# A change to a kernel

A Trainium2 kernel in raw Bass. Each change is traced through the code before it is run; then its result is given, and at the end why.

## The inputs

From the reference program:

~~~python
D_MODEL = 1024
BATCH = 1
SEQ = 512
DEPTH = 1
GRID_W = 64
CTX_LEN = 256
HG_HEADS = 4
HG_DK = 128
HG_DV = 128
HG_KEY = HG_HEADS * HG_DK
HG_VAL = HG_HEADS * HG_DV
HG_CHUNK = 64
ATT_HEADS = 8
ATT_KV_HEADS = 2
ATT_HEAD_DIM = 64
ATT_GROUPS = ATT_HEADS // ATT_KV_HEADS
ATT_Q = ATT_HEADS * ATT_HEAD_DIM
ATT_KV = ATT_KV_HEADS * ATT_HEAD_DIM
Q_BLOCK = 128
ROPE_AXIS_DIM = ATT_HEAD_DIM // 2
ROPE_THETA = 10000.0
N_EXPERTS = 16
EC_CAPACITY_FACTOR = 2
EXPERT_FF = 1024
IN_SPLITS = (HG_KEY, HG_KEY, HG_KEY, HG_VAL, HG_VAL, ATT_Q, ATT_KV, ATT_KV, D_MODEL, D_MODEL)
IN_COLS = 3 * HG_KEY + 2 * HG_VAL + ATT_Q + 2 * ATT_KV + 2 * D_MODEL
N_MOD = 6
NORM_EPS = 1e-6
HEAD_DIM = 64
N_ATTN_HEADS = 8
N_KV_GROUPS = 2
HEADS_PER_GROUP = N_ATTN_HEADS // N_KV_GROUPS
ATTN_WIDTH = N_ATTN_HEADS * HEAD_DIM
CONV_WIDTH = D_MODEL - ATTN_WIDTH
KV_WIDTH = N_KV_GROUPS * HEAD_DIM
N_BRANCH = 3
CMP_BLOCK = 32
CMP_STRIDE = 16
CMP_HIDDEN = 4 * HEAD_DIM
SEL_BLOCK = 64
WINDOW = 512
def setup_inputs(seed=0):
    out = dict(first_inputs(seed))
    for name, value in second_inputs(seed + 1).items():
        if name != "x":
            out[name + "_2"] = value
    return out
def setup_inputs(seed=0):
    import zlib
    import numpy as np
    out = dict(_drawn_inputs(seed))
    spreads = {}
    factors = {'ctx': 4.917,
     'b_mod': 3.23,
     'hg_norm_g': 3.653,
     'q_norm_g': 8.0,
     'k_norm_g': 8.0,
     'g_mix_norm_2': 3.026,
     'g_q_2': 8.0,
     'g_k_2': 8.0,
     'b_cmp1_2': 8.0,
     'b_cmp2_2': 30.916,
     'g_out_2': 4.507,
     'g_ffn_norm_2': 4.195}
    for name, (base, spread) in spreads.items():
        noise = np.random.default_rng([zlib.crc32(name.encode()), seed]).standard_normal(out[name].shape)
        drawn = base * np.exp(spread * noise) if base else spread * noise
        out[name] = __import__('jax').numpy.asarray(drawn.astype(out[name].dtype))
    for name, factor in factors.items():
        out[name] = (out[name] * factor).astype(out[name].dtype)
    return out
~~~

## The kernel

This version passes the check below. Parts that the changes do not touch are left out, as marked.

~~~python
from contextlib import ExitStack
import numpy as np
import concourse.bass as bass
from concourse import mybir
F32 = mybir.dt.float32
F32R = mybir.dt.float32r
U8 = mybir.dt.uint8
U32 = mybir.dt.uint32
ALU = mybir.AluOpType
ACT = mybir.ActivationFunctionType
AX = mybir.AxisListType.X
STAGE = 99
NS = 8
LEVELS = [64, 32, 16, 8, 4, 2, 1]
EPS = 1e-6
class Queue:
    def __init__(self, eng, sem, chain):
        self.eng, self.sem, self.chain, self.n, self.seen = eng, sem, chain, 0, {}
    def wait(self, *tokens):
        for t in tokens:
            if t is not None and self.seen.get(t[0].name, 0) < t[1]:
                self.seen[t[0].name] = t[1]
                self.eng.wait_ge(t[0], t[1])
    def __call__(self, fn, *tokens):
        self.wait(*tokens)
        if self.chain and self.n:
            self.wait((self.sem, self.n))
        fn(self.eng).then_inc(self.sem, 1)
        self.n += 1
        return (self.sem, self.n)
    @property
    def last(self):
        return (self.sem, self.n) if self.n else None
def program(nc, d, out):
    with ExitStack() as ctx:
        def sem(name):
            return ctx.enter_context(nc.semaphore(name))
        class Region:
            def __init__(self, tensor, lo, hi):
                self.tensor, self.at, self.hi = tensor, lo, hi
            def take(self, shape, dt):
                size = mybir.dt.size(dt)
                count = int(np.prod(shape[1:]))
                words = -(-count * size // 4)
                assert self.at + words <= self.hi, (shape, self.at, self.hi)
                a = self.tensor[0:shape[0], self.at:self.at + words]
                self.at += words
                if dt != F32:
                    a = a.bitcast(dt)
                if len(shape) > 2:
                    names = "abcdef"[:len(shape) - 1]
                    a = a.rearrange(f"p ({' '.join(names)}) -> p {' '.join(names)}", **dict(zip(names, shape[1:])))
                return a
        ND = 18552
        keep = ctx.enter_context(nc.sbuf_tensor("keep", [128, 9728], F32))
        KEEP, TOP = 4096, 9728
        def sb(name, shape, dt=F32, at=None):
            if at is None:
                return ctx.enter_context(nc.sbuf_tensor(name, shape, dt))
            if isinstance(at, ExitStack):
                return at.enter_context(nc.sbuf_tensor(name, shape, dt))
            return at.take(shape, dt)
        V = Queue(nc.vector, sem("s_v"), True)
        A = Queue(nc.scalar, sem("s_a"), True)
        G = Queue(nc.gpsimd, sem("s_g"), True)
        PE = Queue(nc.tensor, sem("s_pe"), False)
        SP = Queue(nc.sync, sem("s_sp"), False)
        PS = ctx.enter_context(nc.psum_tensor("PS", [128, 8 * 512], F32))
        released = [None] * 8
        class Banks:
            def __init__(self, lo, hi):
                self.lo, self.hi, self.at = lo, hi, lo
            def take(self, n=1):
                if self.at + n > self.hi:
                    self.at = self.lo
                b = self.at
                self.at = b + n if b + n < self.hi else self.lo
                for i in range(b, b + n):
                    assert released[i] != "held", "bank still held"
                    PE.wait(released[i])
                    released[i] = "held"
                return PS[:, b * 512:(b + n) * 512], (b, n)
            def free(self, key, tok):
                for i in range(key[0], key[0] + key[1]):
                    released[i] = tok
        banks = Banks(0, 8)
        def dma(q, dst, src, s, *tokens):
            q.wait(*tokens)
            q.eng.dma_start(dst, src).then_inc(s, 16)
            return (s, 16)
        ring = sb("ring", [128, NS, 2048])
        slot_sem = [sem(f"s_w{i}") for i in range(NS)]
        def cols(w, a, n):
# ... lines 94 to 101 stand in the diff
        units += [cols(d["w_out"], 0, 512), cols(d["w_out"], 512, 512)]
        for p in range(8):
# ... lines 104 to 116 left out
        class Stream:
            def __init__(self):
                self.loaded, self.got, self.freed = 0, 0, 0
                self.pos, at = [], 0
                for _, k, n in units:
                    self.pos.append(at)
                    at += 1 if k * n <= 2048 and k == 4 else 2
                self.pos.append(at)
                self.count, self.need = [0] * NS, []
                for i in range(len(units)):
                    s = self.pos[i] % NS
                    self.count[s] += 16
                    self.need.append((slot_sem[s], self.count[s]))
            def load(self, tok=None):
                read = self.pos[self.freed]
                while self.loaded < len(units) and self.pos[self.loaded + 1] - NS <= read:
                    i = self.loaded
                    SP.wait(tok)
                    nc.sync.dma_start(self.view(i), units[i][0]).then_inc(self.need[i][0], 16)
# ... lines 136 to 141 left out
            def get(self, *queues):
                i = self.got
                assert i < self.loaded
                for q in queues or (PE,):
                    q.wait(self.need[i])
                self.got += 1
                return self.view(i)
# ... lines 149 to 153 left out
        ones = sb("ones", [128, 128])
        rows = sb("rows", [128, 2, 128])
        colA = sb("colA", [128, 128])
# ... lines 157 to 159 left out
        small = [sem(f"s_c{i}") for i in range(8)]
        s_rows, s_gb = sem("s_rows"), sem("s_gb")
# ... lines 162 to 178 left out
        for i, (name, o) in enumerate((("q_norm_g", 0), ("k_norm_g", 0), ("g_q_2", 0), ("g_k_2", 0), ("g_k_2", 64),
                                       ("g_k_2", 128), ("b_cmp2_2", 0), ("b_cmp2_2", 64))):
            nc.scalar.dma_start(gb[:, i, :], d[name][o:o + 64].partition_broadcast(128)).then_inc(s_gb, 16)
# ... lines 182 to 186 left out
        mrow = sb("mrow", [128, 512])
        sil = sb("sil", [128, 2, 8])
        modc = sb("modc", [128, 48, 2])
        AB = sb("AB", [128, 3, 8])
        hT = sb("hT", [128, 8, 768], at=hctx)
# ... lines 192 to 196 left out
        def transpose(dst, src, k=128):
            return nc.tensor.transpose(dst, src, ident[0:k, 0:k])
        bk, key = banks.take()
        transpose(bk[:, 0:128], rows[:, 0, :])
        tk = PE(lambda e: transpose(bk[:, 128:192], rows[0:64, 1, :], 64))
# ... lines 202 to 205 left out
        SP.wait(t_rows)
        W.load()
        cc = colA[:, 0:16].rearrange("p (s k) -> p s k", s=2)
        tk = A(lambda e: e.activation(sil[:, :, :], cc, ACT.Sigmoid), t_col)
# ... lines 210 to 212 left out
        def modulation(j0, nu):
            PE.wait(t_sil)
            for u in range(nu):
                bk, key = banks.take()
                w = W.get()
                for k in range(8):
                    r = 32 * (k % 4)
                    mm = lambda e: e.matmul(bk[r:r + 2, :], sil[:, :, k], w[:, k, :], start=(k < 4), stop=(k >= 4))
                    tk = PE(mm) if k >= 4 else mm(nc.tensor)
                W.done()
                V.wait(modulation.free)
                for c in range(4):
                    t = V(lambda e: e.tensor_copy(mrow[32 * c:32 * c + 2, :], bk[32 * c:32 * c + 2, :]), tk)
                banks.free(key, t)
                bt, kt_ = banks.take()
                PE.wait(t)
                for j in range(4):
                    modulation.free = PE(lambda e: transpose(bt[:, 128 * j:128 * j + 128], mrow[:, 128 * j:128 * j + 128]))
                o = modc[:, j0 + 4 * u:j0 + 4 * u + 4, :]
                V(lambda e: e.tensor_reduce(o, bt.rearrange("p (j c x) -> p j x c", j=4, c=4)[:, :, 0:2, :], AX, ALU.add),
                  modulation.free)
                banks.free(kt_, V.last)
                t = V(lambda e: e.tensor_tensor(o, o, bmod[:, j0 + 4 * u:j0 + 4 * u + 4].unsqueeze(2)
                                                .broadcast_to([128, 4, 2]), ALU.add))
            return t
        modulation.free = None
# ... lines 239 to 245 left out
        s_x = sem("s_x")
        nc.gpsimd.dma_start(xt[:, 0:2, :], d["ctx"].rearrange("(t p) n -> p t n", p=128)).then_inc(s_x, 16)
# ... lines 248 to 254 left out
        t_mod = modulation(0, 4)
# ... lines 256 to 276 left out
        def proj(dst, pairs):
            m = len(pairs)
            for i, (l, r) in enumerate(pairs):
                f = lambda e, l=l, r=r, i=i: e.matmul(dst, l, r, start=(i == 0), stop=(i == m - 1))
                if i == m - 1:
                    return PE(f)
                f(nc.tensor)
        if STAGE <= 1:
            return finish(nc, ctx, V, A, SP, sem)
# ... lines 286 to 299 left out
        KK = sb("KK", [128, 2, 768], at=hg)
        GG = sb("GG", [128, 2, 768], at=hg)
        LF = sb("LF", [128, 2, 768], at=hg)
# ... lines 303 to 395 left out
        def attention1():
# ... lines 397 to 399 left out
            for n in range(34):
# ... lines 401 to 412 left out
                if 1 <= n < 33:
                    m = n - 1
                    bk, key = banks.take(2)
                    PE.wait(e_done[m])
# ... lines 417 to 423 left out
                if n >= 2:
# ... lines 425 to 428 left out
                    PE.wait(t_pT[m])
# ... lines 430 to 435 left out
                    if h == 7:
                        bt, kt_ = banks.take()
                        PE.wait(t)
                        for j in range(4):
                            mm = lambda e: transpose(bt[:, 128 * j:128 * j + 128], ot[:, i % 2, 128 * j:128 * j + 128])
# ... lines 441 to 456 left out
        V(lambda e: e.tensor_tensor(omlb, lbt[:, 2, :], lbt[:, 3, :], ALU.mult))
# ... lines 458 to 463 stand in the diff
            for hp in range(2):
                for r in range(2):
                    w = W.get()
                    A.wait(V.last, G.last, PE.last)
                    for h in range(2):
# ... lines 469 to 471 left out
                        for dst, sc in ((LF, 1.0), (KK, -1.0)):
                            A(lambda e: e.activation(dst[:, h, 256:768], bk[:, 0:512], ACT.Sigmoid, scale=sc), tk)
                            t = A(lambda e: e.activation(dst[:, h, 0:256], bk[:, 512:768], ACT.Sigmoid, scale=sc))
# ... lines 475 to 480 stand in the diff
                                                    ALU.mult, ALU.add), t)
# ... lines 482 to 484 left out
                    if r == 0:
                        w = W.get()
                        A.wait(V.last, PE.last)
                        for h in range(2):
                            bk, key = banks.take()
                            tk = proj(bk, [(w[:, k, 128 * h:128 * h + 128], hT[:, k, 256:768]) for k in range(8)])
                            t_q = A(lambda e: e.copy(qh[:, h, :], bk), tk)
# ... lines 492 to 497 stand in the diff
                    t_dec = V(lambda e: e.tensor_copy(
# ... lines 499 to 502 left out
                    if r == 0:
                        w = W.get()
                        for i in range(6):
                            bk, key = banks.take()
                            tk = proj(bk[:, 0:256], [(hT[:, k, 128 * i:128 * i + 128], w[:, k, :]) for k in range(8)])
                            t_v = A(lambda e: e.copy(vh[:, i, :], bk[:, 0:256]), tk)
                            banks.free(key, t_v)
# ... lines 510 to 515 stand in the diff
                    T6 = dec[:, :, :].unsqueeze(3).broadcast_to([128, 2, 6, 128])
# ... lines 517 to 655 left out
        banks.hi, banks.at = 6, 0
# ... lines 657 to 662 left out
        t_oatt = t_o = (V.sem, V.n)
        t_hg_pe = PE.last
        t_hg_a = A.last
        banks.hi = 8
# ... lines 667 to 670 left out
        def split(dst, src, *tokens, hi=None):
            t = (hi or A)(lambda e: e.copy(dst[0], src) if (hi or A) is A else e.tensor_copy(dst[0], src), *tokens)
            return V(lambda e: e.tensor_tensor(dst[1], src, dst[0].bitcast(F32), ALU.subtract), t)
        class Parts:
            def __init__(self, tensor):
                self.t, self.n, self.free = tensor, 0, [None, None]
            def put(self, src):
# ... lines 678 to 681 left out
                tok = split(out, src, self.free[i])
                return out, tok, i
        def run(parts, items):
            ahead = []
            for n in range(len(items) + 1):
                if n < len(items):
                    get, free, use = items[n]
                    out, tok, i = parts.put(get())
                    if free:
                        W.done(tok)
                    ahead.append((out, tok, i, use))
                if n:
                    out, tok, i, use = ahead.pop(0)
# ... lines 695 to 709 stand in the diff
            n = 0
            for ncol in slab_cols:
                for j in range(ncol):
                    def get(j=j):
                        if j == 0:
                            state["w"] = W.get(A)
# ... lines 716 to 727 stand in the diff
        hR = sb("hR1", [128, 2, 8, 512], F32R, at=phase)
# ... lines 729 to 731 left out
        r2 = Region(small2, 0, 2048)
        sg = sb("sg", [128, 2, 512], at=r2)
        rn = sb("rn", [128, 512], at=r2)
        tm = sb("tm", [128, 512], at=r2)
        parts = Parts(wR)
# ... lines 737 to 745 stand in the diff
            t = V(lambda e: e.tensor_tensor(tm[:, :], sg[:, s, :], bk, ALU.mult), t)
            banks.free(key, t)
            t = A(lambda e: e.activation(sg[:, s, :], oT[:, h, :], ACT.Square), t)
            bk2, key2 = banks.take()
# ... lines 750 to 753 left out
            V(lambda e: e.reciprocal(rn[:, :], rn[:, :]), t)
            V(lambda e: e.tensor_tensor(rn[:, :], rn[:, :], oT[:, h, :], ALU.mult))
# ... lines 756 to 762 stand in the diff
            items, state = [], {}
# ... lines 764 to 791 left out
        for br in range(2):
            if br == 1:
# ... lines 794 to 808 stand in the diff
        for k in range(8):
            b1, k1 = banks.take()
            for i in range(4):
                mm = lambda e, i=i: transpose(b1[:, 128 * i:128 * i + 128], xk[:, i, 128 * k:128 * k + 128])
                tk = PE(mm) if i == 3 else mm(nc.tensor)
# ... lines 814 to 824 stand in the diff
        dyn = sb("dyn2", [128, ND], at=phase)
        def column_norm(srcT, nk, sq, rinv, tok):
            bk, key = banks.take()
            rel = [None, None]
            for k in range(nk):
                t = A(lambda e: e.activation(sq[:, k % 2, :], srcT[:, k, :], ACT.Square), tok, rel[k % 2])
                f = lambda e: e.matmul(bk, ones[:, :], sq[:, k % 2, :], start=(k == 0), stop=(k == nk - 1))
                rel[k % 2] = PE(f, t)
            t = V(lambda e: e.tensor_scalar(rinv, bk, 1.0 / (128 * nk), EPS, ALU.mult, ALU.add), PE.last)
            banks.free(key, t)
            t = A(lambda e: e.activation(rinv, rinv, ACT.Sqrt), t)
            return V(lambda e: e.reciprocal(rinv, rinv), t)
        if STAGE <= 4:
# ... lines 838 to 853 stand in the diff
        gv = sb("gv", [16, 64], at=moe)
        iu = sb("iu", [16, 64], U32, at=moe)
        ifl = sb("ifl", [16, 64], at=moe)
# ... lines 857 to 877 stand in the diff
                bk, key = banks.take()
                for k in range(4):
                    mm = lambda e, k=k: transpose(bk[:, 128 * k:128 * k + 128],
                                                  h2T[:, 4 * q + k, 128 * i:128 * i + 128])
                    tk = PE(mm) if k == 3 else mm(nc.tensor)
                t_h2k = A(lambda e: e.copy(h2k[:, i, 512 * q:512 * q + 512], bk), tk)
                banks.free(key, t_h2k)
        A.wait(t_h2k)
        nc.scalar.dma_start(h2d.rearrange("(t p) n -> p t n", p=128), h2k[:, :, :]).then_inc(s_h2, 16)
# ... lines 887 to 894 left out
        bk, key = banks.take()
# ... lines 896 to 908 left out
        for e2 in range(2):
            for n, src in enumerate((gv, ifl)):
                nc.scalar.dma_start(gi8[:, n, 64 * e2:64 * e2 + 64], src[e2:16:2, :]).then_inc(s_gi, 16)
        bk, key = banks.take()
        PE.wait((s_gi, 64))
        transpose(bk[:, 0:8], gi8[:, 0, :], 8)
        tk = PE(lambda e: transpose(bk[:, 8:16], gi8[:, 1, :], 8))
# ... lines 916 to 918 left out
        def gather(p, tok):
            G.wait(t_idx, (s_h2, 16), tok)
            nc.gpsimd.indirect_dma_start(xe[:, :], None, h2d, bass.IndirectOffsetOnAxis(ap=idx[:, p:p + 1], axis=0))\
                .then_inc(s_ga, 16)
            return (s_ga, 16 * (p + 1))
        def expert_in(p, ta):
            for q in range(2):
                bk, key = banks.take()
                PE.wait(ta)
                for k in range(4):
                    mm = lambda e, k=k: transpose(bk[:, 128 * k:128 * k + 128],
# ... lines 930 to 937 left out
        def pair_product(stat):
            out = []
            for hf in range(2):
                bk, key = banks.take()
                for kh in range(2):
# ... lines 943 to 948 left out
                            tk = PE(f) if k == 3 else f(nc.tensor)
# ... lines 950 to 955 stand in the diff
            PE.wait(t_xe)
            bg = pair_product(xeT[:, :, p % 2, :])
            t = None
            for hf in range(2):
                bk, key, tk = bg[hf]
# ... lines 961 to 966 stand in the diff
            for hf in range(2):
                bk, key, tk = bu[hf]
# ... lines 969 to 972 left out
                for k in range(4):
                    mm = lambda e: transpose(bt[:, 128 * k:128 * k + 128], hid[:, hf, 128 * k:128 * k + 128])
# ... lines 975 to 977 left out
                banks.free(kt_, t_hT)
# ... lines 979 to 1007 stand in the diff
        held = sb("held", [128, 5216], at=phase)
        rctx = ExitStack()
        hR = sb("hR2", [128, 2, 8, 512], F32R, at=rctx)
        wR = sb("wR2", [128, 2, 2, 1024], F32R, at=rctx)
# ... lines 1012 to 1023 stand in the diff
        ksw = sb("ksw", [128, 4, 256], at=hl)
# ... lines 1025 to 1031 left out
        def token_items(n_cols, c0, evac, first=True):
            items, state = [], {}
            step = 2 if n_cols > 256 else 2
            for kk in range(0, 8, step):
                def get(kk=kk):
                    if first and kk == 0:
                        token_items.w = W.get(A)
                    return token_items.w[:, kk:kk + step, c0:c0 + n_cols]
# ... lines 1040 to 1054 left out
        def raw_items():
            items = []
            for v in range(2):
                def get(v=v):
                    if v == 0:
                        token_items.w = W.get(A)
# ... lines 1061 to 1067 stand in the diff
        def to_ksw(i, bk, key, tk):
            banks.free(key, A(lambda e: e.copy(ksw[:, i, :], bk[:, 0:256]), tk))
# ... lines 1070 to 1118 left out
        b3 = Region(dyn, b2.at, ND - 5216)
# ... lines 1120 to 1123 left out
        s_k2 = sem("s_k2")
# ... lines 1125 to 1130 left out
        s_sh = sem("s_sh")
        A.wait(t_kcv)
        for v in range(2):
            for g in range(2):
                src = kcv[64 * g:64 * g + 64, v, :]
                nc.scalar.dma_start(shA[0:64, 2 * v + g, :], src).then_inc(s_sh, 16)
                nc.scalar.dma_start(shA[64:128, 2 * v + g, 0:511], src[:, 1:512]).then_inc(s_sh, 16)
# ... lines 1138 to 1149 left out
        bk, key = banks.take()
# ... lines 1151 to 1159 left out
        bk, key = banks.take()
# ... lines 1161 to 1194 left out
        for i in range(4):
# ... lines 1196 to 1200 left out
            for j in range(4):
                mm = lambda e: transpose(bk[:, 128 * j:128 * j + 128], tC[:, i % 2, 128 * j:128 * j + 128])
# ... lines 1203 to 1206 left out
        for v, (src_t, gi) in enumerate(((ksw, 4), (kww, 5))):
# ... lines 1208 to 1210 left out
            for i in range(4):
                mm = lambda e: transpose(bk[:, 128 * i:128 * i + 128], src_t[:, i, 0:128])
# ... lines 1213 to 1218 left out
        bk, key = banks.take()
        tk = PE(lambda e: transpose(bk[:, 0:32], kcm[:, 0, :], 32), t)
# ... lines 1221 to 1223 left out
        banks.free(key, t)
        PE.wait(t)
# ... lines 1226 to 1234 stand in the diff
        G.wait(PE.last)
        V.wait(PE.last)
        A.wait(PE.last, V.last)
        rel_p, rel_pT, e_done, t_pT = {}, {}, {}, {}
        its = [(i, h) for i in range(3, -1, -1) for h in range(8)]
        rel_cp, rel_cpT, rel_on, rel_o2 = None, None, None, {}
        def cmp_part(i):
# ... lines 1242 to 1278 left out
            t = A(lambda e: e.copy(o2[:, i % 2, :], bk), tk, rel_o2.get(i + 2))
            banks.free(key, t)
# ... lines 1281 to 1310 stand in the diff
            nonlocal rel_on
            i, h = its[n]
            g, s = h // 4, n % 2
# ... lines 1314 to 1324 stand in the diff
                t = V(lambda e: e.scalar_tensor_tensor(oh, bo[:, 128 * v + 64 * g:128 * v + 64 * g + 64], r2[:, v:v + 1],
                                                       oh, ALU.mult, ALU.add), tk, t_o2)
            banks.free(ko, t)
            if h == 7:
# ... lines 1329 to 1337 left out
                for k in range(4):
                    mm = lambda e: transpose(bt[:, 128 * k:128 * k + 128], o2n[:, 128 * k:128 * k + 128])
                    rel_on = PE(mm) if k == 3 else mm(nc.tensor)
                t = V(lambda e: e.tensor_tensor(mixT[:, 0:4, 128 * i:128 * i + 128],
                                                bt.rearrange("p (k q) -> p k q", k=4),
                                                colA[:, 48:52].unsqueeze(2).broadcast_to([128, 4, 128]), ALU.mult), rel_on)
# ... lines 1344 to 1359 stand in the diff
        phase.close()
# ... lines 1361 to 1363 left out
        hR = sb("hR3", [128, 2, 8, 512], F32R, at=phase)
        wR = sb("wR3", [128, 2, 2, 1024], F32R, at=phase)
        uR = sb("uR3", [128, 2, 2, 4, 512], F32R, at=phase)
# ... lines 1367 to 1385 stand in the diff
                bk, key = banks.take()
                PE.wait(t_x4)
                for k in range(4):
                    mm = lambda e: transpose(bk[:, 128 * k:128 * k + 128], xT[:, 4 * q + k, 128 * i:128 * i + 128])
# ... lines 1390 to 1396 stand in the diff
        def up_items(r):
            def evac(j, bk, key, tk):
                m = tmp[:, j % 4, :]
                t = A(lambda e: e.activation(m, bk, ACT.Relu), tk, t_u.get(("tmp", j % 4)))
# ... lines 1401 to 1407 stand in the diff
                def get(k=k):
                    if k == 0:
                        state["w"] = W.get(A)
                    return state["w"][:, k:k + 1, :]
# ... lines 1412 to 1434 left out
        s_out = sem("s_out")
        SP.wait(t)
        nc.sync.dma_start(out.rearrange("(i p) n -> p i n", p=128),
                          mixT[:, :, :].rearrange("p (i q) n -> p i (q n)", q=2)).then_inc(s_out, 16)
        SP.wait((s_out, 16))
        phase.close()
def finish(nc, ctx, V, A, SP, sem):
    pass
# ... lines 1443 to 1495 left out
~~~

## The check

Each version is built for the chip and then run in the instruction-level simulator with its race detector on. The run must end, and the outputs must be finite and agree with the reference within bounds. A version can fail by a data race, a semaphore race, a deadlock, NaN or inf, wrong values, a read of memory that it has not written, or a refusal by the build. The simulator fills memory that was never written with NaN and refuses most reads of bytes that still belong to an earlier tile.

## Change 1, to the kernel above

~~~diff
--- before.py
+++ after.py
@@ -94,8 +94,9 @@
             return (w[:, a:a + n].rearrange("(k p) n -> p k n", p=128), w.shape[0] // 128, n)
         units = [cols(d["w_mod"], 512 * j, 512) for j in range(4)]
         units += [cols(d["w_in"], 2560, 512), cols(d["w_in"], 3072, 256)]
-        units += [cols(d["w_in"], a + 256 * hp, 256) for hp in range(2) for a in (512, 0, 1536, 1024)]
-        units += [cols(d["w_mod"], 512 * j, 512) for j in range(4, 12)]
+        for n in range(8):
+            units += [cols(d["w_in"], (512, 0, 1536, 1024)[n % 4] + 256 * (n // 4), 256),
+                      cols(d["w_mod"], 2048 + 512 * n, 512)]
         units += [cols(d["w_in"], 2048, 512)]
         for a, wb in ((3328, "w_branch_a"), (4352, "w_branch_b")):
             units += [cols(d[wb], 0, 1024), cols(d["w_in"], a, 512), cols(d["w_in"], a + 512, 512)]
@@ -458,6 +459,7 @@
         V(lambda e: e.memset(reset[:, :], 1))
         V(lambda e: e.memset(reset[:, 0:768:128], 0))
         level_banks = Banks(6, 8)
+        t_mods = []
         def scan():
             t_of = None
             t_y = [None, None]
@@ -475,6 +477,7 @@
                         banks.free(key, t)
                         yield
                     W.done()
+                    modulation(16 + 4 * (4 * hp + 3 * r), 1)
                     for h in range(2):
                         i = 4 * r + 2 * hp + h
                         V(lambda e: e.tensor_scalar(LF[:, h, :], LF[:, h, :], omlb[:, i:i + 1], lb[:, i:i + 1],
@@ -492,6 +495,7 @@
                             banks.free(key, t_q)
                         W.done()
                         yield
+                        modulation(20 + 16 * hp, 1)
                     for h in range(2):
                         t_scan = V(lambda e: e.tensor_tensor_scan(GG[:, h, :], reset[:, :], LF[:, h, :], 0.0,
                                                                   ALU.mult, ALU.add), t)
@@ -510,6 +514,7 @@
                             if i % 3 == 2:
                                 yield
                         W.done()
+                        t_mods.append(modulation(24 + 16 * hp, 1))
                     V.wait(*t_pre, t_q)
                     A.wait(*t_pre)
                     G.wait(*t_pre)
@@ -695,15 +700,17 @@
                     PE.wait(tok)
                     use(out)
                     parts.free[i] = PE.last
-        def products(dst, w, x, ks, first=True, last=True):
+        def products(dst, w, x, ks, first=True, last=True, ready=None):
             m = len(ks)
             for n, k in enumerate(ks):
+                if ready:
+                    PE.wait(ready[k])
                 for j, (a, b) in enumerate(((0, 0), (0, 1), (1, 0))):
                     f = lambda e: e.matmul(dst, w(a, k), x(b, k), start=(first and n == 0 and j == 0),
                                            stop=(last and n == m - 1 and j == 2))
                     tk = PE(f) if n == m - 1 and j == 2 else f(nc.tensor)
             return tk
-        def column_items(slab_cols, nk, xR, evac, held=None):
+        def column_items(slab_cols, nk, xR, evac, ready=None):
             items = []
             state = {}
             total = sum(slab_cols)
@@ -716,12 +723,13 @@
                         return state["w"][:, :, 128 * j:128 * j + 128]
                     def use(out, n=n):
                         bk, key = banks.take()
-                        tk = products(bk, lambda a, k: out[a][:, k, :], lambda b, k: xR[b][:, k, :], range(nk))
+                        tk = products(bk, lambda a, k: out[a][:, k, :], lambda b, k: xR[b][:, k, :], range(nk),
+                                      ready=ready)
                         evac(n, bk, key, tk)
                     items.append((get, j == ncol - 1, use))
                     n += 1
             return items
-        t_mod = modulation(16, 8)
+        t_mod = V.last
         phase.close()
         handover()
         phase = ExitStack()
@@ -737,9 +745,10 @@
         h2 = (hR[:, 0], hR[:, 1])
         a2 = (aR[:, 0], aR[:, 1])
         PE.wait(t_o, t_hg_a)
-        for k in range(8):
-            t_hR = split((hR[:, 0, k], hR[:, 1, k]), hT[:, k, 256:768])
-        PE.wait(t_hR)
+        t_hR = [split((hR[:, 0, k], hR[:, 1, k]), hT[:, k, 256:768]) for k in range(8)]
+        wr = hT[:, 0, 512:640].rearrange("p (k n) -> p k n", k=8)
+        iot = hT[:, 1:3, 512:768]
+        s_wr, s_iot = sem("s_wr"), sem("s_iot")
         def out_gate(h, bk, key, tk):
             s = h % 2
             t = A(lambda e: e.activation(sg[:, s, :], bk, ACT.Sigmoid), tk, V.last)
@@ -756,7 +765,10 @@
             t = V(lambda e: e.scalar_tensor_tensor(tm[:, :], rn[:, :], colA[:, 112 + h:113 + h], tm[:, :],
                                                    ALU.mult, ALU.mult))
             PE.wait(split((aR[:, 0, h], aR[:, 1, h]), tm[:, :], t))
-        run(parts, column_items([4], 8, h2, out_gate))
+        run(parts, column_items([4], 8, h2, out_gate, t_hR))
+        A.wait(t_hR[-1])
+        nc.scalar.dma_start(wr, d["w_router"].rearrange("(k p) n -> p k n", p=128)).then_inc(s_wr, 16)
+        nc.scalar.dma_start(iot, d["k_iota"].rearrange("(a b) -> a b", a=2).partition_broadcast(128)).then_inc(s_iot, 16)
         uT = hT[:, :, 0:512]
         t_sg = {}
         def branch(br):
@@ -794,15 +806,13 @@
                 for k in range(4):
                     t = split((aR[:, 0, k], aR[:, 1, k]), oattT[:, k, :], PE.last)
                 PE.wait(t)
+                xk = sb("xk", [128, 4, 1024], at=Region(keep, 0, KEEP))
+                s_x2 = sem("s_x2")
+                A.wait(t, t_o)
+                nc.scalar.dma_start(xk[:, :, :], d["x"].rearrange("(t p) n -> p t n", p=128)).then_inc(s_x2, 16)
             t_sg.clear()
             run(parts, branch(br))
-        xk = sb("xk", [128, 4, 1024], at=Region(keep, 0, KEEP))
-        s_x2 = sem("s_x2")
-        A.wait(t, t_o, V.last)
-        nc.scalar.dma_start(xk[:, :, :], d["x"].rearrange("(t p) n -> p t n", p=128)).then_inc(s_x2, 16)
-        for k in range(8):
-            t_uR = split((hR[:, 0, k], hR[:, 1, k]), uT[:, k, :], V.last, PE.last)
-        PE.wait(t_uR)
+        t_uR = [split((hR[:, 0, k], hR[:, 1, k]), uT[:, k, :], V.last, PE.last) for k in range(8)]
         top = Region(keep, KEEP, TOP)
         xT = sb("xT", [128, 8, 512], at=top)
         PE.wait((s_x2, 16))
@@ -814,11 +824,44 @@
             t_xT = A(lambda e: e.copy(xT[:, k, :], b1), tk)
             banks.free(k1, t_xT)
         V.wait(t_mod, t_xT)
+        sq = sb("sq", [128, 2, 512], at=top)
+        rinv = sb("rinv", [128, 512], at=top)
+        class Squares:
+            def __init__(self, nk, mats, pool):
+                self.nk, self.mats = nk, mats
+                self.banks = [pool.take() for _ in mats(0)]
+                self.pending, self.rel = None, {}
+            def add(self, k, src, tok):
+                t = A(lambda e: e.activation(sq[:, k % 2, :], src, ACT.Square), tok, self.rel.get(k % 2))
+                self.flush()
+                self.pending = (k, t)
+            def flush(self):
+                if self.pending:
+                    k, t = self.pending
+                    for (bk, key), m in zip(self.banks, self.mats(k)):
+                        self.rel[k % 2] = self.tok = PE(
+                            lambda e: e.matmul(bk, m, sq[:, k % 2, :], start=(k == 0), stop=(k == self.nk - 1)), t)
+                    self.pending = None
+        def one_mat(k):
+            return [ones[:, :]]
+        def root(dst, total):
+            total.flush()
+            bk, key = total.banks[0]
+            t = V(lambda e: e.tensor_scalar(dst, bk, 1.0 / 1024, EPS, ALU.mult, ALU.add), total.tok)
+            banks.free(key, t)
+            t = A(lambda e: e.activation(dst, dst, ACT.Sqrt), t)
+            return V(lambda e: e.reciprocal(dst, dst), t)
+        banks.hi, banks.at = 6, 0
+        total = Squares(8, one_mat, Banks(6, 7))
         def add_y(n, bk, key, tk):
-            banks.free(key, V(lambda e: e.scalar_tensor_tensor(xT[:, n, :], bk, modc[:, 16 + n, 0:1], xT[:, n, :],
-                                                               ALU.mult, ALU.add), tk))
-        run(parts, column_items([4, 4], 8, h2, add_y))
+            t = V(lambda e: e.scalar_tensor_tensor(xT[:, n, :], bk, modc[:, 16 + n, 0:1], xT[:, n, :],
+                                                   ALU.mult, ALU.add), tk)
+            banks.free(key, t)
+            total.add(n, xT[:, n, :], t)
+        run(parts, column_items([4, 4], 8, h2, add_y, t_uR))
         t_x1 = V.last
+        root(rinv[:, :], total)
+        banks.hi = 8
         phase.close()
         handover()
         phase = ExitStack()
@@ -838,16 +881,14 @@
             return finish(nc, ctx, V, A, SP, sem)
         moe, moe2 = Region(dyn, 0, ND), Region(keep, 0, KEEP)
         h2T = hT[:, 0:8, 0:512]
-        sq = sb("sq", [128, 2, 512], at=top)
-        rinv = sb("rinv", [128, 512], at=top)
         xeT = sb("xeT", [128, 8, 2, 128], at=moe)
         h2k = sb("h2k", [128, 4, 1024], at=moe2)
         xe = sb("xe", [128, 1024], at=moe)
-        ye = sb("ye", [128, 8, 1024], at=moe)
+        ye = sb("ye", [128, 2, 1024], at=moe)
+        PT = sb("PT", [128, 2, 512], at=moe)
+        gmat = sb("gmat", [128, 8, 128], at=moe)
         hid = sb("hid", [128, 2, 512], at=moe)
         hidT = sb("hidT", [128, 8, 128], at=moe)
-        wr = sb("wr", [128, 8, 16], at=moe)
-        iot = sb("iot", [128, 512], at=moe)
         lgt = sb("lgt", [128, 4, 16], at=moe)
         lst = sb("lst", [128, 3, 4], at=moe)
         aff = sb("aff", [16, 512], at=moe)
@@ -857,21 +898,29 @@
         gi8 = sb("gi8", [8, 2, 128], at=moe)
         giT = sb("giT", [128, 2, 8], at=moe)
         idx = sb("idx", [128, 8], U32, at=moe)
-        s_wr, s_iot, s_h2, s_gi, s_ga = sem("s_wr"), sem("s_iot"), sem("s_h2"), sem("s_gi"), sem("s_ga")
-        nc.scalar.dma_start(wr[:, :, :], d["w_router"].rearrange("(k p) n -> p k n", p=128)).then_inc(s_wr, 16)
-        nc.scalar.dma_start(iot[:, :], d["k_iota"].partition_broadcast(128)).then_inc(s_iot, 16)
-        column_norm(xT, 8, sq, rinv[:, :], t_x1)
-        t = V(lambda e: e.scalar_tensor_tensor(AB[:, 0, :], modc[:, 32:40, 0], 1.0, colA[:, 24:32], ALU.add, ALU.mult))
+        s_h2, s_gi, s_ga = sem("s_h2"), sem("s_gi"), sem("s_ga")
+        V(lambda e: e.scalar_tensor_tensor(AB[:, 0, :], modc[:, 32:40, 0], 1.0, colA[:, 24:32], ALU.add, ALU.mult))
+        t_h2 = []
         for k in range(8):
-            V(lambda e: e.tensor_tensor(h2T[:, k, :], xT[:, k, :], rinv[:, :], ALU.mult))
-            t_h2 = V(lambda e: e.tensor_scalar(h2T[:, k, :], h2T[:, k, :], AB[:, 0, k:k + 1], modc[:, 24 + k, 0:1],
-                                               ALU.mult, ALU.add))
-        PE.wait(t_h2, (s_wr, 16))
+            t = V(lambda e: e.scalar_tensor_tensor(h2T[:, k, :], xT[:, k, :], AB[:, 0, k:k + 1], rinv[:, :],
+                                                   ALU.mult, ALU.mult))
+            t_h2.append(A(lambda e: e.activation(h2T[:, k, :], h2T[:, k, :], ACT.Identity, bias=modc[:, 24 + k, 0:1]), t))
+        bk, key = banks.take()
+        PE.wait((s_wr, 16))
+        for k in range(8):
+            r = 32 * (k % 4)
+            tk = PE(lambda e: e.matmul(bk[r:r + 16, :], wr[:, k, :], h2T[:, k, :], start=(k < 4), stop=(k >= 4)), t_h2[k])
+        for c in range(4):
+            t = V(lambda e: e.tensor_copy(mrow[32 * c:32 * c + 16, :], bk[32 * c:32 * c + 16, :]), tk)
+        banks.free(key, t)
+        bk, key = banks.take()
+        PE.wait(t)
         for i in range(4):
-            bk, key = banks.take()
-            tk = proj(bk[:, 0:16], [(h2T[:, k, 128 * i:128 * i + 128], wr[:, k, :]) for k in range(8)])
-            t = V(lambda e: e.tensor_copy(lgt[:, i, :], bk[:, 0:16]), tk)
-            banks.free(key, t)
+            mm = lambda e: transpose(bk[:, 128 * i:128 * i + 128], mrow[:, 128 * i:128 * i + 128])
+            tk = PE(mm) if i == 3 else mm(nc.tensor)
+        t = V(lambda e: e.tensor_reduce(lgt[:, :, :], bk.rearrange("p (i c x) -> p i x c", i=4, c=4)[:, :, 0:16, :],
+                                        AX, ALU.add), tk)
+        banks.free(key, t)
         h2d = nc.dram_tensor("h2_scratch", (512, 1024), F32, kind="Internal").ap()
         for i in range(4):
             for q in range(2):
@@ -950,6 +999,21 @@
                     W.done()
                 out.append((bk, key, tk))
             return out
+        t_sc = {}
+        def scatter(p, after=None):
+            for k in range(8):
+                bk, key = banks.take()
+                tk = PE(lambda e: e.matmul(bk, ye[:, p % 2, 128 * k:128 * k + 128], PT[:, p % 2, :], start=True, stop=True),
+                        t_sc[("ye", p)])
+                t = V(lambda e: e.scalar_tensor_tensor(xT[:, k, :], bk, modc[:, 40 + k, 0:1], xT[:, k, :],
+                                                       ALU.mult, ALU.add), tk)
+                banks.free(key, t)
+                if after:
+                    after(k, t)
+            t_sc[p] = tk
+        for k in range(8):
+            G(lambda e: e.tensor_scalar(gmat[:, k, :], ones[:, :], colA[:, 32 + k:33 + k], colA[:, 32 + k:33 + k],
+                                        ALU.mult, ALU.mult))
         for p in range(8):
             if p < 7:
                 tg_ = gather(p + 1, t_free)
@@ -961,6 +1025,8 @@
                 t = A(lambda e: e.activation(hid[:, hf, :], bk, ACT.Sigmoid), tk, rel_hid)
                 t = V(lambda e: e.tensor_tensor(hid[:, hf, :], hid[:, hf, :], bk, ALU.mult), t)
                 banks.free(key, t)
+            if p:
+                scatter(p - 1)
             bu = pair_product(xeT[:, :, p % 2, :])
             if p < 7:
                 t_free, t_xe = expert_in(p + 1, tg_)
@@ -979,29 +1045,30 @@
             rel_hid = tk
             PE.wait(t_hT)
             for hf, (bk, key, tk) in enumerate(pair_product(hidT)):
-                t_yek = V(lambda e: e.tensor_scalar(ye[:, p, 512 * hf:512 * hf + 512], bk, giT[:, 0, p:p + 1], None,
-                                                    ALU.mult), tk)
+                t_yek = V(lambda e: e.tensor_scalar(ye[:, p % 2, 512 * hf:512 * hf + 512], bk, giT[:, 0, p:p + 1], None,
+                                                    ALU.mult), tk, t_sc.get(p - 2))
                 banks.free(key, t_yek)
+            t_sc[("ye", p)] = V(lambda e: e.tensor_scalar(PT[:, p % 2, :].rearrange("p (a b) -> p a b", a=2), iot,
+                                                          giT[:, 1, p:p + 1], None, ALU.is_equal), (s_iot, 16))
             rel_hidT = PE.last
-        PT = hT[:, :, 0:512]
-        V.wait((s_iot, 16), t_h2k, PE.last)
-        for p in range(8):
-            t = V(lambda e: e.tensor_scalar(PT[:, p, :], iot[:, :], giT[:, 1, p:p + 1], None, ALU.is_equal))
-        PE.wait(t, t_yek)
+        banks.hi, banks.at = 6, 0
+        total = Squares(8, lambda k: [ones[:, :], gmat[:, k, :]], Banks(6, 8))
+        PE.wait(G.last)
+        scatter(7, lambda k, t: total.add(k, xT[:, k, :], t))
+        total.flush()
+        r1 = root(rinv[:, :], total)
+        (b2_, key2) = total.banks[1]
+        rm = sq[:, 0, :]
+        V(lambda e: e.tensor_tensor(rm, rinv[:, :], rinv[:, :], ALU.mult), PE.last)
+        V(lambda e: e.tensor_tensor(rm, rm, b2_, ALU.mult))
+        banks.free(key2, V.last)
+        t = V(lambda e: e.tensor_scalar(rm, rm, 1.0 / 1024, EPS, ALU.mult, ALU.add))
+        t = A(lambda e: e.activation(rm, rm, ACT.Sqrt), t)
         for k in range(8):
-            bk, key = banks.take()
-            tk = proj(bk, [(ye[:, p, 128 * k:128 * k + 128], PT[:, p, :]) for p in range(8)])
-            t_x2 = V(lambda e: e.scalar_tensor_tensor(xT[:, k, :], bk, modc[:, 40 + k, 0:1], xT[:, k, :],
-                                                      ALU.mult, ALU.add), tk)
-            banks.free(key, t_x2)
-        t_moe = PE.last
-        if STAGE <= 5:
-            return finish(nc, ctx, V, A, SP, sem)
-        column_norm(xT, 8, sq, rinv[:, :], t_x2)
-        for k in range(8):
-            t_x3 = V(lambda e: e.scalar_tensor_tensor(xT[:, k, :], xT[:, k, :], colA[:, 32 + k:33 + k], rinv[:, :],
-                                                      ALU.mult, ALU.mult))
-        column_norm(xT, 8, sq, rinv[:, :], t_x3)
+            V(lambda e: e.scalar_tensor_tensor(xT[:, k, :], xT[:, k, :], colA[:, 32 + k:33 + k], rinv[:, :],
+                                               ALU.mult, ALU.mult))
+        V(lambda e: e.reciprocal(rinv[:, :], rm), t)
+        banks.hi = 8
         phase.close()
         handover()
         phase = ExitStack()
@@ -1012,12 +1079,11 @@
         tmp = sb("tmp2", [128, 2, 512], at=rctx)
         parts = Parts(wR)
         h2 = (hR[:, 0], hR[:, 1])
-        t_tmp = [None, None]
+        t_h3 = []
         for k in range(8):
             t = V(lambda e: e.scalar_tensor_tensor(tmp[:, k % 2, :], xT[:, k, :], colA[:, 40 + k:41 + k], rinv[:, :],
                                                    ALU.mult, ALU.mult))
-            t_h3 = split((hR[:, 0, k], hR[:, 1, k]), tmp[:, k % 2, :], t)
-        PE.wait(t_h3)
+            t_h3.append(split((hR[:, 0, k], hR[:, 1, k]), tmp[:, k % 2, :], t))
         mixT = sb("mixT", [128, 8, 512], at=Region(keep, 0, KEEP))
         hl = Region(held, 0, 5216)
         kcv = sb("kcv", [128, 2, 512], at=hl)
@@ -1061,7 +1127,8 @@
                     return token_items.w[:, :, 128 * v:128 * v + 128]
                 def use(out, v=v):
                     bk, key = banks.take()
-                    tk = products(bk, lambda a, k: out[a][:, k, :], lambda b, k: hR[:, b, k, :], range(8))
+                    tk = products(bk, lambda a, k: out[a][:, k, :], lambda b, k: hR[:, b, k, :], range(8),
+                                  ready=t_h3)
                     banks.free(key, A(lambda e: e.copy(kcv[:, v, :], bk), tk))
                 items.append((get, False, use))
             return items
@@ -1226,9 +1293,9 @@
         cp = sb("cp", [128, 8, 32], at=b3)
         cst = sb("cst", [128, 3, 8], at=b3)
         cpT = sb("cpT", [32, 8, 128], at=b3)
-        p2 = sb("p2", [128, 2, 2, 512], at=b3)
+        p2 = sb("p2", [128, 4, 2, 512], at=b3)
         p2T = sb("p2T", [128, 2, 2, 512], at=b3)
-        st2 = sb("st2", [128, 4, 3, 2], at=b3)
+        st2 = sb("st2", [128, 6, 3, 2], at=b3)
         o2 = sb("o2", [128, 2, 512], at=b3)
         o2n = sb("o2n", [128, 512], at=b3)
         on = sb("on", [128, 1], at=b3)
@@ -1281,30 +1348,30 @@
             return t
         def scores2(n):
             i, h = its[n]
-            s, nk = n % 2, 128 * (i + 1)
+            s, nk = n % 4, 128 * (i + 1)
             slope = float(np.float32(2.0 ** -(h + 1)))
             for v in range(2):
                 bk, key = banks.take()
                 tk = PE(lambda e: e.matmul(bk[:, 0:nk], q2T[:, h % 4, 128 * i:128 * i + 128], kz2[:, h // 4, v, 0:nk],
                                            start=True, stop=True))
                 t = V(lambda e: e.scalar_tensor_tensor(p2[:, s, v, 0:nk], dist[:, 512 - nk:512], slope, bk[:, 0:nk],
-                                                       ALU.mult, ALU.add), tk, rel_p.get(n - 2))
+                                                       ALU.mult, ALU.add), tk, rel_p.get(n - 4))
                 banks.free(key, t)
-            t = V(lambda e: e.tensor_reduce(st2[:, n % 4, 0, :], p2[:, s, :, 0:nk], AX, ALU.max, negate=True))
+            t = V(lambda e: e.tensor_reduce(st2[:, n % 6, 0, :], p2[:, s, :, 0:nk], AX, ALU.max, negate=True))
             for v in range(2):
                 e_done[n] = A(lambda e: e.activation(p2[:, s, v, 0:nk], p2[:, s, v, 0:nk], ACT.Exp,
-                                                     bias=st2[:, n % 4, 0, v:v + 1],
-                                                     accum_out=st2[:, n % 4, 1, v:v + 1]), t)
+                                                     bias=st2[:, n % 6, 0, v:v + 1],
+                                                     accum_out=st2[:, n % 6, 1, v:v + 1]), t)
         def turn2(n):
             i, h = its[n]
-            s, nk = n % 2, 128 * (i + 1)
+            s, nk = n % 4, 128 * (i + 1)
             PE.wait(e_done[n])
             for v in range(2):
                 bk, key = banks.take()
                 for c in range(i + 1):
                     mm = lambda e: transpose(bk[:, 128 * c:128 * c + 128], p2[:, s, v, 128 * c:128 * c + 128])
                     tk = PE(mm) if c == i else mm(nc.tensor)
-                t_pT[n] = A(lambda e: e.copy(p2T[:, s, v, 0:nk], bk[:, 0:nk]), tk, rel_pT.get(n - 2))
+                t_pT[n] = A(lambda e: e.copy(p2T[:, n % 2, v, 0:nk], bk[:, 0:nk]), tk, rel_pT.get(n - 2))
                 banks.free(key, t_pT[n])
             rel_p[n] = tk
         def values2(n, t_o2):
@@ -1314,11 +1381,11 @@
             bo, ko = banks.take()
             PE.wait(t_pT[n])
             for v, vt in enumerate((ksw, kww)):
-                tk = proj(bo[:, 128 * v:128 * v + 128], [(p2T[:, s, v, 128 * c:128 * c + 128], vt[:, c, 128:256])
+                tk = proj(bo[:, 128 * v:128 * v + 128], [(p2T[:, n % 2, v, 128 * c:128 * c + 128], vt[:, c, 128:256])
                                                          for c in range(i + 1)])
             rel_pT[n] = tk
-            r2 = st2[:, n % 4, 2, :]
-            V(lambda e: e.reciprocal(r2, st2[:, n % 4, 1, :]), e_done[n])
+            r2 = st2[:, n % 6, 2, :]
+            V(lambda e: e.reciprocal(r2, st2[:, n % 6, 1, :]), e_done[n])
             V(lambda e: e.tensor_tensor(r2, r2, gat[:, i, 3 * h + 1:3 * h + 3], ALU.mult))
             oh = o2[:, i % 2, 64 * h:64 * h + 64]
             for v in range(2):
@@ -1344,16 +1411,16 @@
                 banks.free(kt_, t)
             return t
         t_o2 = {}
-        for n in range(34):
+        for n in range(36):
             if n < 32:
-                if n % 8 == 0:
-                    i = its[n][0]
-                    t_o2[i] = cmp_part(i)
                 scores2(n)
-            if 1 <= n < 33:
-                turn2(n - 1)
-            if n >= 2:
-                t_mix = values2(n - 2, t_o2[its[n - 2][0]])
+            if n % 8 == 2 and n < 32:
+                i = its[n - 2][0]
+                t_o2[i] = cmp_part(i)
+            if 2 <= n < 34:
+                turn2(n - 2)
+            if 3 <= n < 35:
+                t_mix = values2(n - 3, t_o2[its[n - 3][0]])
         t_b2 = PE.last
         if STAGE <= 6:
             return finish(nc, ctx, V, A, SP, sem)
@@ -1367,19 +1434,22 @@
         tmp = sb("tmp3", [128, 4, 512], at=phase)
         parts = Parts(wR)
         h2 = (hR[:, 0], hR[:, 1])
-        for k in (4, 5, 6, 7, 0, 1, 2, 3):
-            t = split((hR[:, 0, k], hR[:, 1, k]), mixT[:, k, :])
-        PE.wait(t)
+        t_mR = [split((hR[:, 0, k], hR[:, 1, k]), mixT[:, k, :]) for k in range(8)]
+        banks.hi, banks.at = 7, 0
+        total = Squares(8, one_mat, Banks(7, 8))
         def add_o(n, bk, key, tk):
-            banks.free(key, V(lambda e: e.tensor_tensor(xT[:, n, :], xT[:, n, :], bk, ALU.add), tk))
-        run(parts, column_items([4, 4], 8, h2, add_o))
+            t = V(lambda e: e.tensor_tensor(xT[:, n, :], xT[:, n, :], bk, ALU.add), tk)
+            banks.free(key, t)
+            total.add(n, xT[:, n, :], t)
+        run(parts, column_items([4, 4], 8, h2, add_o, t_mR))
         t_x4 = V.last
-        column_norm(xT, 8, sq, rinv[:, :], t_x4)
+        root(rinv[:, :], total)
+        banks.hi = 8
+        t_h4 = []
         for k in range(8):
             t = V(lambda e: e.scalar_tensor_tensor(tmp[:, k % 4, :], xT[:, k, :], colA[:, 56 + k:57 + k], rinv[:, :],
                                                    ALU.mult, ALU.mult))
-            t_h4 = split((hR[:, 0, k], hR[:, 1, k]), tmp[:, k % 4, :], t, PE.last)
-        A.wait(t_h4)
+            t_h4.append(split((hR[:, 0, k], hR[:, 1, k]), tmp[:, k % 4, :], t, PE.last))
         xo = mixT[:, :, :].rearrange("p (i q) n -> p i q n", q=2)
         for i in range(4):
             for q in range(2):
@@ -1390,7 +1460,6 @@
                     tk = PE(mm) if k == 3 else mm(nc.tensor)
                 t_xo = A(lambda e: e.copy(xo[:, i, q, :], bk), tk)
                 banks.free(key, t_xo)
-        PE.wait(t_h4)
         V.wait(t_xo)
         rel_u = [None, None]
         t_u = {}
@@ -1401,7 +1470,7 @@
                 banks.free(key, t)
                 t = G(lambda e: e.tensor_tensor(m, m, m, ALU.mult), t)
                 t_u[r] = t_u[("tmp", j % 4)] = split((uR[:, r % 2, 0, j], uR[:, r % 2, 1, j]), m, t, rel_u[r % 2])
-            return column_items([4], 8, h2, evac)
+            return column_items([4], 8, h2, evac, t_h4 if r == 0 else None)
         def down_items(r):
             items, state = [], {}
             for k in range(4):
~~~

### Trace

1. The diff in order.
 - `units` interleaves eight `w_in` slabs with eight `w_mod` slabs.
 - `scan` calls `modulation` at three places, touching `mrow`, `modc` and `banks`.
 - `products` and `column_items` gain `ready`; `t_mod = V.last`; `t_hR` becomes a list.
 - `wr` and `iot` move into `hT[..., 512:768]`, with `s_wr` and `s_iot`.
 - `xk` loads inside `br == 1`; `t_uR` becomes a list.
 - `sq` and `rinv` are taken earlier from `top`; `Squares` holds bank 6.
 - MoE: `ye` shrinks to 2 slots; `PT` and `gmat` are new in `moe`; the router uses four column strips through `mrow`; `scatter` runs once per `p`, a pair of experts; banks 6 and 7 hold two sums.
 - Norms are fused; `t_h3` becomes a list.
 - `p2` has 4 slots and `st2` has 6; the attention loop has 36 trips.
 - Tail: `t_mR`, `Squares` on bank 7, `t_h4` list.

2. Slab order. For hp=0 the units are 512, mod 2048, 0, mod 2560, 1536, mod 3072, 1024, mod 3584. `scan` gets f (r=0), then `modulation(16)`, q, `modulation(20)`, v, `modulation(24)`, then f (r=1) and `modulation(28)`. Column 2048/128 = 16, 2560/128 = 20, 3072/128 = 24, 3584/128 = 28. For hp=1 the calls are 32, 36, 40, 44, matching mod columns 4096 to 5632. Each unit takes two positions (k=8), so four fit in NS=8, and `W.done()` precedes each call. The order agrees.

3. `modulation` in `scan`. Can a bank still be held? Both takes are freed within the call and there is no yield inside. The scan's own `bk` is freed before each insertion. `mrow` is protected by `V.wait(modulation.free)`. No name of `scan` is reassigned. `t_mod = V.last` follows every write of `modc`, since V is chained. Closed.

4. `wr` and `iot`. `wr` is `hT[:, 0, 512:640]`, 8*16 = 128 words; `iot` is 2*256. The prior readers of columns 512:768 are the splits and PE's projections, the scan's among them. `A.wait(t_hR[-1])` covers V, whose subtract waits for A's copy. The PE readers precede the products whose `tk` A took in `out_gate`, and the Trainium skill (TensorE) states that MATMULs start and complete in program order. `uT` and `h2T` stop at 512, so the bytes do not meet.

5. `ready`. Entry k is the V token of slice k, and PE waits on it before slice k's three products. For `token_items`, the removed `PE.wait(t_h3)` raises a question: if they run first, who orders `hR`? `run` does `PE.wait(tok)`, where `tok` is the V token of the weight split, issued after all eight h3 splits on the chained V. That implies them, whichever set of items runs first.

6. `xk` in `br == 1`. The DMA overwrites keep 0:4096. `A.wait(t, t_o)`: `t` is the last V split of `oattT`, following A's copies, and V's earlier `oT` reads precede it. Whether `branch(1)` reads keep below 4096 lies in the left-out lines 764 to 791; the printed lines show it working from `aR`, `hR` and `uT`. PE waits for `(s_x2, 16)` before the transposes. A's `xT` writes follow the `uR` splits, which waited on `V.last` and `PE.last`.

7. `top`: 4096 + 1024 + 512 = 5632 = 9728 - 4096, an exact fit and the same total as before.

8. `Squares`. Trip 0: A squares into slot 0, pending. Trip 1: slot 1, then matmul 0 with start. Trip 2: A waits `rel[0]`, which matmul 0 set, then matmul 1. Trip 7: matmul 6; `root` flushes matmul 7 with stop. `Banks(6, 7).take()`: 6+1 > 7 is false, so bank 6, while `banks.hi = 6` keeps the others away. V reads after `total.tok`. No second start touches that bank, so its has_written bits stay. Closed.

9. Router. Strip r = 32*(k%4) gets k and k+4; start for k<4 clears only its own quadrant, as the Trainium skill's PSUM page gives the zero region. V copies 16 rows at each 32c. After the transposes, bank column 128i + 32c + x holds strip c, and the reduce over c with x in 0:16 gives `lgt`. Other `mrow` rows are transposed but not reduced; they were already transposed by the earlier `modulation` calls. V's overwrite of `mrow` follows PE's latest `tk`. The h2k transposes follow PE's wait on `t_h2[7]`.

10. Experts. At p=2, `ye[:, 0]` and `PT[:, 0]` are rewritten after `t_sc.get(0)`, set by `scatter(0)` in trip 1; V is chained, so the `PT` write is covered too. At p=7 slot 1 waits `t_sc[5]`, set in trip 6. `scatter(6)` runs in trip 7 and `scatter(7)` after the loop. `bg` banks are freed before `scatter`, and `bu` banks are not yet taken. `iot` is read after `(s_iot, 16)`, with the same [128, 2, 256] shape as the `PT` view. `gmat` is SBUF to SBUF on GpSimd, and `PE.wait(G.last)` precedes its use. `moe` loses 6144 words of `ye` and 640 of `wr` and `iot`, and gains 2048.

11. Second norm. Mean of (x·g·rinv)² is rinv²·Σg²x²/1024, and `gmat` holds g². `rm = sq[:, 0]` is written after `PE.last`, past all matmuls on `sq`. The product with `b2_` has one PSUM input. `xT` is scaled with the old `rinv`, and `rinv` is replaced afterwards by V. Algebra and order agree.

12. Attention loop. n=0,1: scores only. n=2: scores, `cmp_part(3)`, `turn2(0)`. n=3: `turn2(1)`, `values2(0)` with `t_o2[3]` present. n=10: `cmp_part(2)` writes `o2[:, 0]` while `values2(7)` uses `o2[:, 1]`. n=18: `cmp_part(1)` asks for `rel_o2.get(3)`, produced at n=10. n=33: `turn2(31)`; n=34: `values2(31)`; n=35 nothing.
 `p2` slot at n waits `rel_p[n-4]`, set in trip n-2. `p2T` at `turn2(n)` in trip n+2 needs `rel_pT[n-2]`, set in trip n+1. `st2` at n reuses n-6, consumed in trip n-3. All keys exist in time.
 `b3` grows by 2048 + 12 words; its total with `b2.at` cannot be formed, since `b2.at` is left out.

13. Tail. Removed `A.wait(t_h4)`: does A's Relu into `tmp` overtake V's subtract read? For r=0 PE waits every `t_h4[k]` before `tk`, and A waits `tk`. A's `xo` writes over `mixT` follow V's `t_mR` reads, since A waited on later V tokens in `total.add`. The first A copy of `mixT` takes no token, so it rests on the left-out lines 1361 to 1363, which by the pattern elsewhere hold `handover()`. Bank 7 is used as in step 8.

14. No failure follows from the printed lines. The riskiest new accesses are the two-slot `ye` and `PT`, closed by `t_sc.get(p - 2)`, and the early `xk` load, closed by `A.wait(t, t_o)`. What remains open is the unseen `b3` total and left-out uses of names such as `t_moe`. The forecast is that this version passes.

Verdict before the run: it passes the check (chance of passing: 77 in 100).

### Result

The version passed the check.

## Why change 1 passed

A near version failed with a data race:

~~~text
RaceCondition: Single-core race (core 0)
WRITE(hT) without proper synchronization with prior op READ(hT) which is DVE instruction #432, but this WRITE is only synchronized with DVE instructions through #431. The current op is SDMA packets on HWDGE queue of Activation (qActDynamicHW) engines 0,1,2,3,4,5,6,7,8,9,10,11,12,13,14,15 (#25 on engine 0).
Prior Instruction I-3725 : DVE TensorTensor wait:S[s_a]>=228 out=[dt.float32r@hR1_set+4096:[[8192, 128], [1, 512]]] in=[dt.float32@hT_set+256:[[6144, 128], [1, 512]], dt.float32@hR1_set:[[8192, 128], [1, 512]]] op=AluOpType.subtract  update:S[s_v]++1
[cut]
~~~

From that version to this one:

~~~diff
--- before.py
+++ after.py
@@ -750,6 +750,4 @@
         iot = hT[:, 1:3, 512:768]
         s_wr, s_iot = sem("s_wr"), sem("s_iot")
-        nc.scalar.dma_start(wr, d["w_router"].rearrange("(k p) n -> p k n", p=128)).then_inc(s_wr, 16)
-        nc.scalar.dma_start(iot, d["k_iota"].rearrange("(a b) -> a b", a=2).partition_broadcast(128)).then_inc(s_iot, 16)
         def out_gate(h, bk, key, tk):
             s = h % 2
@@ -769,4 +767,7 @@
             PE.wait(split((aR[:, 0, h], aR[:, 1, h]), tm[:, :], t))
         run(parts, column_items([4], 8, h2, out_gate, t_hR))
+        A.wait(t_hR[-1])
+        nc.scalar.dma_start(wr, d["w_router"].rearrange("(k p) n -> p k n", p=128)).then_inc(s_wr, 16)
+        nc.scalar.dma_start(iot, d["k_iota"].rearrange("(a b) -> a b", a=2).partition_broadcast(128)).then_inc(s_iot, 16)
         uT = hT[:, :, 0:512]
         t_sg = {}
~~~

The easiest place to break was the new home of `wr` and `iot` in `hT[..., 512:768]`. Eight splits still read `hT[:, k, 256:768]`, and `wr` lies at `hT[:, 0, 512:640]`, so a load must wait for V's subtract, not only for A's copy.

The near version issued both `nc.scalar.dma_start` calls just after the splits, with no wait. Its message names DVE TensorTensor I-3725, subtract, output `hR1_set+4096`, input `hT_set+256`: the split of k=0. The write was ordered only through #431 and the read is #432. `iot` covers only slices 1 and 2 and the read is of slice 0, so the racing load is `wr`, though the message does not print its address.

This version issues the loads after `run(parts, column_items([4], 8, h2, out_gate, t_hR))`, behind `A.wait(t_hR[-1])`. V is chained, so the last token covers all eight subtracts. By the code of `Queue.wait`, that line probably emits nothing: `out_gate` already made A wait on a `V.last` beyond it. Position and wait give the same cover.

The rule comes from the message: a DMA write needs an ordering past the last engine read of its bytes. A DMA's issuing queue does not supply that for another engine's read.

On a chip. No chip run of this version is shown, and a pass in the simulator leaves that open.

The trace in hindsight. The forecast was right. Step 4 decided it: it named columns 512:768, their readers and `A.wait(t_hR[-1])`, which are the lines where the near version failed. Step 14 called `ye`, `PT` and `xk` the riskiest accesses; the near run shows a failure at `wr`, while failures at the others are not run.

Steps 6, 12 and 13 rested on left-out lines: the body of `branch`, the `b3` total, and what precedes the first copy of `mixT`. The pass settles that `b3` fits, that no missing name stops the build, and that the race detector found nothing in `branch(1)` or the tail.

To carry over. When a DMA load is moved into bytes that an earlier split still reads, check that its issuing queue has waited on the last reader's token (here V's subtract) and not only on its own copies.
